# A change to a kernel

A Trainium2 kernel in raw Bass. Each change is traced through the code before it is run; then its result is given, and at the end why.

## The inputs

From the reference program:

~~~python
D_MODEL = 1024
BATCH = 1
SEQ = 128
DEPTH = 2
DEC_BATCH = 1
DEC_SEQ = 512
PAST_LEN = 128
GRID_W = 64
N_MIXERS = 2
N_MLA_LAYERS = (DEPTH + 1) // 2
N_NAT_LAYERS = DEPTH // 2
MLA_HEADS = 16
MLA_NOPE_DIM = 64
MLA_ROPE_DIM = 32
MLA_V_DIM = 64
MLA_Q_LORA = 384
MLA_KV_LORA = 256
MLA_IN_DIM = MLA_Q_LORA + MLA_KV_LORA + MLA_ROPE_DIM
MLA_SCALE = (MLA_NOPE_DIM + MLA_ROPE_DIM) ** -0.5
ROPE_THETA = 10000.0
NAT_HEADS = 16
NAT_HEAD_DIM = D_MODEL // NAT_HEADS
NAT_SCALE = NAT_HEAD_DIM ** -0.5
WIN_H = 8
WIN_W = 16
Q_COLS = WIN_W
K_COLS = 2 * WIN_W
N_COL_BLOCKS = GRID_W // Q_COLS
N_EXPERTS = 16
N_GROUPS = 4
EXPERTS_PER_GROUP = N_EXPERTS // N_GROUPS
TOPK_GROUPS = 1
TOP_K = 2
D_EXPERT = 256
Q_BLOCK = 128
NORM_EPS = 1e-6
NEG_INF = -1e30
kernel_name = 'hybrid_mla_natten_grouped_moe_diffusion_step'
~~~

The reference program's inputs, by name, type and shape:

~~~text
x_prompt: float32 [1, 128, 1024]
x_sample: float32 [1, 512, 1024]
cache_mla_ckv: float32 [1, 1, 128, 256]
cache_mla_krope: float32 [1, 1, 128, 32]
cache_nat_k: float32 [1, 1, 128, 16, 64]
cache_nat_v: float32 [1, 1, 128, 16, 64]
c: float32 [1, 1024]
c_ctx: float32 [1024]
w_ada: float32 [2, 1024, 6144]
b_ada: float32 [2, 6144]
norm_mix: float32 [2, 1024]
norm_ffn: float32 [2, 1024]
norm_final: float32 [1024]
mla_w_in: float32 [1, 1024, 672]
mla_q_norm: float32 [1, 384]
mla_w_uq: float32 [1, 384, 1536]
mla_kv_norm: float32 [1, 256]
mla_w_ukv: float32 [1, 256, 2048]
mla_w_o: float32 [1, 1024, 1024]
nat_w_qkv: float32 [1, 1024, 3072]
nat_rpb: float32 [1, 16, 15, 31]
nat_w_o: float32 [1, 1024, 1024]
w_router: float32 [1024, 16]
router_bias: float32 [16]
moe_w_gate: float32 [2, 16, 1024, 256]
moe_w_up: float32 [2, 16, 1024, 256]
moe_w_down: float32 [2, 16, 256, 1024]
~~~

## The kernel

This version passes the check below. Parts that the changes do not touch are left out, as marked.

~~~python
from contextlib import ExitStack
import numpy as np
import concourse.bass as bass
from concourse import mybir
F32 = mybir.dt.float32
I32 = mybir.dt.int32
U32 = mybir.dt.uint32
ALU = mybir.AluOpType
ACT = mybir.ActivationFunctionType
AXX = mybir.AxisListType.X
P = 128
D = 1024
KD = D // P
NT = 5
CTX = 4
# ... lines 16 to 19 left out
NOPE, ROPE, VD = 64, 32, 64
QD = NOPE + ROPE
# ... lines 22 to 24 left out
NAT_SCALE = 64.0 ** -0.5
E, G4, DE = 16, 4, 256
EPS = 1e-6
NEG = -1e30
# ... lines 29 to 98 left out
def build(nc, a, o):
    with ExitStack() as ctx:
        def sem(name):
            return ctx.enter_context(nc.semaphore(name))
        def sb(name, n, parts=P, dt=F32):
            return ctx.enter_context(nc.sbuf_tensor(name, [parts, n], dt))
# ... lines 105 to 107 left out
        HT = sb("ht", KD * TOK)
# ... lines 109 to 123 left out
        PS = ctx.enter_context(nc.psum_tensor("PS", [P, 8 * 512], F32))
# ... lines 125 to 130 left out
        def row(i):
            return R[:, i * D:(i + 1) * D]
        def w_place(slot, n):
            return R[:, 0:n] if slot == 3 else X[:, 0:n] if slot == 4 else W[:, slot * 4096:slot * 4096 + n]
        def w_(slot, k, n):
            return w_place(slot, k * n).rearrange("p (k n) -> p k n", k=k)
# ... lines 137 to 141 left out
        def bank(b, n=512, at=0):
            return PS[:, b * 512 + at:b * 512 + at + n]
        hT = HT[:, :].rearrange("p (k t) -> p k t", k=KD)
        OT = hT
        HB = [big(7296 + i * D, D) for i in range(NT)]
        HM = [big(5120 + i * D, D) for i in range(NT)]
        tmpw = [big(13824 + i * 512, 512) for i in range(2)]
# ... lines 149 to 162 left out
        kT = big(5120, 5120, KD)
# ... lines 164 to 237 left out
        r_g = sem("gates_in")
        m_acc = sem("ada_sums_on_dve")
        m_mm, m_b, m_cp, m_st, m_tr, m_md = (sem(f"ada_{n}") for n in ("products", "bias_in", "rows", "stored", "transposed", "columns"))
        w_in = [sem(f"w_in{i}") for i in range(5)]
        w_half = sem("w_in3_second_half")
        g_mm, g_ea, g_ed = (sem(f"products_{x}") for x in ("done", "taken_act", "taken_dve"))
        AT_MM = {"win": 0, "uq": 10, "wo0": 42, "vproj": 52, "wo1": 62}
        AT_EA = {"win": 0, "uq": 5, "vproj": 21}
        AT_ED = {"win": 0, "uq": 5, "wo0": 21, "vproj": 31, "wo1": 32}
        l_sd, l_rs, l_n, l_tr, l_ta, l_td, l_rope, l_qr, k_rc = (sem(n) for n in (
            "lat_sqrt", "lat_rstd", "lat_normed", "lat_transposed", "lat_T_act", "lat_T_dve",
            "k_rope_ready", "q_rope_ready", "krope_copied"))
        a_s, a_mx, a_ex, a_ri, a_pt, a_pa, a_pd, a_pv, a_o, a_rc = (sem(f"att_{n}") for n in (
            "scores", "max", "exp", "rinv", "pT", "pT_act", "pT_dve", "pv", "oT", "rinv_column"))
        k_mm, k_ea, k_ed, q_mm, q_ea = (sem(n) for n in ("kT_done", "kT_act", "kT_dve", "qT_done", "qT_act"))
        ORDER = (CTX, 0, 1, 2, 3)
        NW = H // 2 * NT
        QK = tuple(range(8, 16)) + tuple(range(8))
        ADA_QK = (2, 4, 6, 9, 11)
# ... lines 257 to 262 left out
        qk_mm, qk_ea = sem("qkT_done"), sem("qkT_act")
        kc_in, kc_tr, kc_ta = sem("natcache_in"), sem("kc_ko_transposed"), sem("kcT_kout_act")
# ... lines 265 to 289 left out
        SLOTS_ = [[0, 1, 2, 3, 0, 1, 2, 0, 2] + [0, 1] * 4 + [0, 1] + [2] * 4,
# ... lines 291 to 309 left out
        def w_slot(what, l=0, j=0):
            g = 0 if (what, l, j) in LOADS[0] else 1
            n = LOADS[g].index((what, l, j))
            return SLOTS_[g][n], w_rank(g, n)
        def products_done(what, l, j):
            if what == "ada" and l and j > 4:
                return m_acc, 16 * (j - 4)
            if what == "ada":
                return m_mm, l * 12 + (FRONT.index(j) if l * 12 + j < 4 else j) + 1
            if what == "ukv":
                return k_mm, H // 2
            if what == "uq":
                return g_mm, AT_MM["uq"] + (j + 1) * 10
            if what == "qkv" and j < 4:
                return qk_mm, 4 * (QK.index(4 * j) // 4 + 1)
            return g_mm, AT_MM["vproj" if what == "qkv" else what] + 2 * NT - 1 + j % 2
        def last_in(slot, g, n):
            every = [(i, x) for y in range(2) for i, x in zip(SLOTS_[y], LOADS[y])]
            return [x for i, x in every[:n + g * len(SLOTS_[0])] if i == slot][-1]
        def w_wait(eng, what, l=0, j=0):
            slot, r = w_slot(what, l, j)
            eng.wait_ge(w_in[slot], 16 * (r + 1))
            return slot
        def mla_blocks(w, par):
            n = blocks_of(0, w) + par
            dst = PTm[w % 2][:, par * 640:par * 640 + n * P].rearrange("p (c r n) -> p c r n", r=2, n=64)
            src = PS[:, (4 + 2 * par) * 512:(6 + 2 * par) * 512].rearrange("p (r c n) -> p c r n", r=2, n=64)
            return dst, src[:, 0:n]
        def nat_blocks(w, r):
            n = 2 * blocks_of(1, w) + 1
            dst = PTn[w % 2][:, 0:n * P].rearrange("p (c r n) -> p c r n", r=2, n=64)[:, :, r]
            return dst, bank(4 + r, n * 64).rearrange("p (c n) -> p c n", n=64)
        def rinv_row(l, w):
            n = blocks_of(l, w)
            return PTm[w % 2][:, 640 + n * P:768 + n * P] if l == 0 else PTn[w % 2][:, n * P:(n + 1) * P]
        def rinv_spread(l, w):
# ... lines 346 to 351 stand in the diff
        @block.sync
        def _(sp):
            sp.dma_start(vecs[0:16, :], a["cond"]).then_inc(s_vec, 16)
            sp.dma_start(const[:, :], a["const"][:, 0:NCONST]).then_inc(s_const, 16)
            def static_load(g, n):
                src = source(*LOADS[g][n])
                slot = SLOTS_[g][n]
                if w_rank(g, n):
                    sp.wait_ge(*products_done(*last_in(slot, g, n)))
                if slot == 3:
                    half = src.shape[1] // 2
                    sp.dma_start(R[:, 0:half], src[:, 0:half]).then_inc(w_in[slot], 16)
                    sp.dma_start(R[:, half:2 * half], src[:, half:]).then_inc(w_half, 16)
                else:
                    sp.dma_start(w_place(slot, src.shape[1]), src).then_inc(w_in[slot], 16)
            for n in range(len(LOADS[0])):
# ... lines 368 to 370 left out
                if LOADS[0][n] == ("ada", 1, 0):
                    sp.wait_ge(q_mm, H)
                    sp.dma_start(GU[0], a["gu"][0][EXPERT[0]]).then_inc(u_in[0], 16)
                    sp.wait_ge(a_o, NW)
# ... lines 375 to 383 left out
            for l in range(DEPTH):
# ... lines 385 to 392 left out
                if l == 1:
                    for h in range(4, H, 2):
                        sp.wait_ge(a_mx, 2 * NW + 10 * (h // 2 - 1))
                        bias_in_head(h)
                        bias_in_head(h + 1)
                    sp.wait_ge(a_o, 2 * NW)
# ... lines 399 to 458 left out
        def _(pool):
# ... lines 460 to 464 left out
            def spread(dst, l, cond, m, sm):
                pool.dma_start(dst, bass.AP(modD.tensor, ((l * 2 + cond) * 48 + m) * P, [[0, P], [1, D]])).then_inc(sm, 16)
# ... lines 467 to 484 left out
            def mod_rows(i):
                pool.wait_ge(m_cp, i + 1)
# ... lines 487 to 510 left out
            pool.wait_ge(g_ea, AT_EA["win"] + 5)
            pool.wait_ge(g_ed, AT_ED["win"] + 5)
            pool.dma_start(o["krope"], lat[:, CTX, QL + KVL:IN_DIM]).then_inc(s_out, 16)
# ... lines 514 to 528 left out
            pool.tensor_copy(krw[:, 5, :], lat[:, CTX, QL + KVL:IN_DIM]).then_inc(l_rope, 1)
            pool.wait_ge(l_n, 10)
            pool.dma_start(o["ckv"], lat[:, CTX, QL:QL + KVL]).then_inc(s_out, 16)
            pool.wait_ge(s_out, 32)
            pool.nop().then_inc(l_qr, 1)
            pool.wait_ge(g_ea, AT_EA["uq"] + 10)
            pool.wait_ge(g_ed, AT_ED["uq"] + 10)
# ... lines 536 to 538 left out
            pool.nop().then_inc(l_qr, 1)
# ... lines 540 to 547 left out
            def attention_1():
# ... lines 549 to 563 left out
                pool.wait_ge(kc_ta, 2)
                pool.dma_start(o["k"], kout).then_inc(ko_out, 16)
                pool.wait_ge(ko_out, 16)
                for j in range(2):
                    pool.wait_ge(g_ea, AT_EA["vproj"] + 9)
                    pool.wait_ge(g_ed, AT_ED["vproj"] + 1)
# ... lines 570 to 573 left out
                pool.dma_start(o["v"], nv[:, CTX, :]).then_inc(s_out, 16)
# ... lines 575 to 577 left out
            for l in range(DEPTH):
# ... lines 579 to 581 left out
                pool.wait_ge(a_o, NW * (l + 1))
# ... lines 583 to 643 left out
        def _(pe):
            def transpose(dst, src, n=P):
                return pe.transpose(dst, src, const[0:n, C_ID:C_ID + n])
# ... lines 647 to 651 left out
            def ada(l, j):
                i = l * 12 + (FRONT.index(j) if l * 12 + j < 4 else j)
                if i >= 2:
                    pe.wait_ge(m_cp, i if 4 <= i <= 16 else i - 1)
                if 13 <= i < 16:
                    pe.wait_ge(m_md, col_rank(i))
                slot = w_wait(pe, "ada", l, j)
# ... lines 659 to 666 left out
            def ada_summed(j):
                i = 12 + j
                pe.wait_ge(m_cp, i - 1)
                pe.wait_ge(m_acc, 16 * (i - 16))
                for c in range(2):
                    pick = const[:, C_PICK + c:C_PICK + c + 2]
                    for g in range(4):
                        ins = pe.matmul(PS[32 * g:32 * g + 2, ada_out_at(i):ada_out_at(i) + P], pick,
                                        acc[c][:, g * P:(g + 1) * P], start=(c == 0), stop=(c == 1))
                ins.then_inc(m_mm, 1)
            def mod_transpose(i):
                pe.wait_ge(m_cp, i + 1)
                if col_rank(i) >= 2:
                    pe.wait_ge(m_md, col_rank(i) - 1)
                transpose(PS[:, mod_at(i):mod_at(i) + P], modrow[:, :]).then_inc(m_tr, 1)
# ... lines 682 to 741 left out
            def first_rows(l, tiles, halves=(0, 1)):
                for t in tiles:
                    pe.wait_ge(rr_hot, 7 * l + t + 1)
                    for b in halves:
                        pe.wait_ge(n_hd, 2 * hrow(f"f{l}", t) + b + 1)
                        if t == 0:
                            pe.wait_ge(g_ed, AT_ED[f"wo{l}"] + 2 * NT - 1 + b)
# ... lines 749 to 758 left out
            def gemm_unit(name, u, n, ks, lhs, rhs, done=None):
                if name == "vproj" and u >= 4:
                    pe.wait_ge(g_ea, AT_EA[name] + u - 2)
                elif u >= 2:
                    if u % 2 == 0:
                        pe.wait_ge(g_ea, AT_EA[name] + u // 2)
                    else:
                        pe.wait_ge(g_ed, AT_ED[name] + u // 2)
# ... lines 767 to 804 left out
            w = [w_(w_wait(pe, "win", 0, j), KD, 336) for j in range(1)]
            for u, (t, j) in enumerate(WIN):
                if u == 2:
                    w.append(w_(w_wait(pe, "win", 0, 1), KD, 336))
                pe.wait_ge(n_ta, NT + (1, 1, 2, 2, 3)[t])
                pe.wait_ge(n_td, NT + (1, 1, 2, 2, 3)[t])
                gemm_unit("win", u, 336, KD, lambda k: hT[:, k, t * P:(t + 1) * P], lambda k: w[j][:, k, :])
                if u in (4, 5, 7, 9):
                    lat_transposes((4, 5, 7, 9).index(u))
            for j in range(2):
                w = w_(w_wait(pe, "uq", 0, j), 3, 768)
                for n in range(2):
                    for t in range(NT):
                        u = (j * 2 + n) * NT + t
                        if u == 0:
                            pe.wait_ge(g_ea, AT_EA["win"] + 5)
                        if u == 1:
                            pe.wait_ge(g_ed, AT_ED["win"] + 5)
                        if u <= 4:
                            pe.wait_ge(l_ta, t + 1)
                        gemm_unit("uq", u, 384, 3, lambda k: cqT[:, k, t * P:(t + 1) * P], lambda k: w[:, k, n * 384:(n + 1) * 384])
# ... lines 826 to 829 left out
                        if u == 13:
# ... lines 831 to 833 left out
                            for kt in range(6):
                                ins = transpose(PS[0:ROPE, kt * P:(kt + 1) * P], krw[:, kt, :])
                            ins.then_inc(l_tr, 1)
            wkv = w_(w_wait(pe, "ukv"), 2, 2048).rearrange("p k (h c) -> p k h c", h=H)
            def k_heads(p, b0=4):
                for n0, n1, b in ((0, 512, b0), (512, 768, b0 + 1)):
                    for k in range(2):
                        for par in range(2):
# ... lines 842 to 866 stand in the diff
                    ada(0, 4 + p)
                if i in (3, 4) and p + 1 < H // 2:
                    pe.wait_ge(a_pa, w - 1)
                    q_head(2 * p + i - 1)
            def mla_scores(w):
                p, i = divmod(w, NT)
                t = ORDER[i]
# ... lines 874 to 884 stand in the diff
                    if t < CTX:
                        pe.matmul(bank(2 * par), lhs, kTh[h % 4][0:QD, 0:512], start=True, stop=True)
                        if par == 0 and w >= 3:
                            pe.wait_ge(a_o, w - 2)
                        ins = pe.matmul(bank(2 * par + 1, P), lhs, kTh[h % 4][0:QD, 512:640], start=True, stop=True)
                    else:
                        ins = pe.matmul(bank(2 * par, P), lhs, kTh[h % 4][0:QD, 640:768], start=True, stop=True)
                    ins.then_inc(a_s, 1)
            def rinv_rows(l, w, at):
                pe.wait_ge(a_ri, NW * l + w + 1)
                return transpose_halves(PS, spread_rinv[l][:, w % 2 * P:(w % 2 + 1) * P], at)
            def mla_pT(w):
                blocks = blocks_of(0, w)
                for par in range(2):
                    at = (4 + 2 * par) * 512
                    if par and w % NT == 0:
                        pe.wait_ge(m_cp, 5 + w // NT)
# ... lines 902 to 904 left out
                    for c in range(blocks):
                        ins = transpose_halves(PS, Pm[w % 2][par][:, c * P:(c + 1) * P], at + c * 64)
# ... lines 907 to 909 left out
            def mla_pv(w):
# ... lines 911 to 914 left out
                pe.wait_ge(a_o, w)
# ... lines 916 to 918 left out
                for c, kt in blocks:
                    for par in range(2):
                        h = 2 * p + par
                        at = par * 640 + c * P
                        ins = pe.matmul(pv_at(0, w)[64 * par:64 * par + 64],
# ... lines 924 to 929 stand in the diff
                    nxt = p + 1 < H // 2
                    if i == 2 and nxt:
                        pe.wait_ge(a_pa, w - 1)
                        k_heads(p + 1)
# ... lines 934 to 937 left out
                    if i in (3, 4) and nxt:
                        pe.wait_ge(q_ea, 2 * p + i)
                if 1 <= w <= NW:
# ... lines 941 to 958 stand in the diff
                            if t and j == 1 and k == 2:
# ... lines 960 to 966 stand in the diff
                        if j == 0 and t:
                            if l == 0:
                                mod_transpose(11 + t)
# ... lines 970 to 986 left out
            def moe(l):
                trips = None
                def rows_T(par, gi):
                    pe.wait_ge(e_gi[l][par], gi)
                    for c in range(KD):
                        ins = transpose(bank(3, P, c * P), gat[par][:, c * P:(c + 1) * P])
                    ins.then_inc(e_tr[l], 1)
                def gateup(b, w_in_, w_ready, rows_ready, between=None):
# ... lines 995 to 997 left out
                    w = GU[b].rearrange("p (k n) -> p k n", k=KD)
                    for k in range(KD):
                        if k == 2 and between is not None:
                            between()
                        ins = pe.matmul(bank(0), gatT[:, k, :], w[:, k, :], start=(k == 0), stop=(k == KD - 1))
# ... lines 1003 to 1048 left out
            def last_part(l, t):
                if l == 0 and t == 3:
                    pe.wait_ge(m_cp, 17)
# ... lines 1052 to 1059 left out
            def v_unit(u):
                t, j = WIN[u]
                gemm_unit("vproj", u, 512, KD, lambda k: hT[:, k, t * P:(t + 1) * P], lambda k: wv[j][:, k, :])
            x_transposes("m1", 0)
            x_transposes("m1", 1)
            wv = [w_(w_wait(pe, "qkv", 0, 4), KD, 512)]
            for u, (t, j) in enumerate(WIN):
                if u == 2:
                    wv.append(w_(w_wait(pe, "qkv", 0, 5), KD, 512))
# ... lines 1069 to 1076 left out
                    last_part(0, 4)
                if u in (5, 8):
                    ada_summed(5 + (5, 8).index(u))
            pe.wait_ge(kc_in, 32)
# ... lines 1081 to 1106 stand in the diff
                if w >= 2:
                    pe.wait_ge(a_mx, 2 * NW + 2 * w - 2)
                    if (w - 2) % NT == 0:
                        pe.wait_ge(a_ex, 2 * NW + 2 * w - 2)
                at = 2 * (w % 2)
                half = [slice(64 * par, 64 * par + 64) for par in range(2)]
                if t < CTX:
                    for par in range(2):
                        pe.matmul(bank(at + par, LOCAL), qT[half[par], p, t * P:(t + 1) * P], kT[half[par], p, KEY0[t]:KEY0[t] + LOCAL],
                                  start=True, stop=True)
                for par in range(2):
                    lhs = qT[half[par], p, t * P:(t + 1) * P]
                    if t < CTX:
                        ins = pe.matmul(bank(at + par, P, LOCAL), lhs, kcT[half[par], p, :], start=True, stop=True)
# ... lines 1121 to 1126 stand in the diff
                    pe.wait_ge(a_pd, NW + w)
                blocks = blocks_of(1, w)
                for par in range(2):
                    at = 4 * 512 + par * (blocks + 1) * 64
# ... lines 1131 to 1133 left out
                    for c in range(blocks):
                        ins = transpose_halves(PS, Pn[w % 3][par][:, c * P:(c + 1) * P], at + c * 64)
                    ins.then_inc(a_pt, 1)
            def nat_pv(w):
# ... lines 1138 to 1141 left out
                if w >= 2:
                    pe.wait_ge(a_o, NW + w - 1)
                vals = [[nv[:, 0], nv[:, 1], nvc], [nvs[:, 0], nvs[:, 1], nvc], [nvs[:, 1], nvs[:, 2], nvc],
                        [nv[:, 2], nv[:, 3], nvc], [nv[:, 4]]][t]
                for c, v in enumerate(vals):
                    for par in range(2):
                        h = 2 * p + par
                        at = (par * (len(vals) + 1) + c) * P
                        ins = pe.matmul(pv_at(1, w)[64 * par:64 * par + 64],
# ... lines 1151 to 1169 stand in the diff
        @block.scalar
        def _(act):
            chain = [0]
            def link(ins):
# ... lines 1174 to 1176 left out
            def rms(s, t):
                i = NORMS.index(s)
                ss, sd = (st[:, n + 5 * i:n + 5 * i + 5] for n in (0, 25))
                link(act.activation((HM if s == "m1" else HB)[t], x_(t), ACT.Square, accum_out=ss[:, t:t + 1]))
                act.activation(sd[:, t:t + 1], ss[:, t:t + 1], ACT.Sqrt, scale=1.0 / D, bias=const[:, C_EPS:C_EPS + 1]).then_inc(n_sd, 1)
            def warm(func):
                act.activation(st[:, 140:141], const[:, C_EPS:C_EPS + 1], func)
            def f_stage(l):
# ... lines 1185 to 1188 left out
                def columns(t):
                    act.wait_ge(n_tr, turned(s, 2 * t + 1))
                    act.activation(hT[:, 0:4, t * P:(t + 1) * P], bank(0).rearrange("p (c n) -> p c n", c=4), ACT.Copy).then_inc(n_ta, 1)
# ... lines 1192 to 1195 left out
                def parts(t):
                    act.wait_ge(rr_lt, NT * l + t + 1)
                    act.activation(lgT[t % 2], bank(3, P, t % 2 * P), ACT.Copy).then_inc(rr_lc, 1)
                warm(ACT.Sqrt)
                for t in range(NT):
                    if t:
# ... lines 1202 to 1205 left out
                        warm(ACT.Sqrt)
# ... lines 1207 to 1229 left out
            for t in range(NT + 1):
# ... lines 1231 to 1233 left out
                if t >= 1:
                    v = t - 1
                    act.wait_ge(n_tr, v + 1)
                    act.activation(hT[:, 0:4, v * P:(v + 1) * P], bank(2 * (v % 2)).rearrange("p (c n) -> p c n", c=4), ACT.Copy).then_inc(n_ta, 1)
# ... lines 1238 to 1248 left out
            def k_half(p, b=4):
                act.wait_ge(k_mm, p + 1)
                act.activation(kTh[2 * p % 4][0:NOPE, :], PS[0:NOPE, b * 512:b * 512 + 768], ACT.Copy).then_inc(k_ea, 1)
            def q_out(h, b=4):
                act.wait_ge(q_mm, h + 1)
                act.activation(qTh[h % 4][0:QD, :], PS[0:QD, b * 512:b * 512 + 640], ACT.Copy).then_inc(q_ea, 1)
            def lat_out(u):
                act.wait_ge(g_mm, AT_MM["win"] + u + 1)
                t, j = WIN[u]
                act.activation(lat[:, t, j * 336:(j + 1) * 336], bank(4, 336), ACT.Copy).then_inc(g_ea, 1)
            def lat_rms(t):
                act.wait_ge(g_ea, AT_EA["win"] + (2, 2, 3, 4, 5)[t])
                act.wait_ge(g_ed, AT_ED["win"] + (1, 2, 3, 4, 5)[t])
                at = 80 + 2 * t
                link(act.activation(junk, lat[:, t, 0:QL], ACT.Square, scale=QL ** -0.5, accum_out=st[:, at:at + 1]))
                link(act.activation(junk[:, 0:KVL], lat[:, t, QL:QL + KVL], ACT.Square, scale=KVL ** -0.5, accum_out=st[:, at + 1:at + 2]))
                act.activation(st[:, at + 10:at + 12], st[:, at:at + 2], ACT.Sqrt, bias=const[:, C_EPS:C_EPS + 1]).then_inc(l_sd, 1)
            def cq_out(t):
                n = t if t < CTX else 5
                act.wait_ge(l_tr, n + 1)
                act.activation(cqT[:, :, t * P:(t + 1) * P], bank(2 * (n % 2), QL).rearrange("p (c n) -> p c n", c=3), ACT.Copy).then_inc(l_ta, 1)
            def q_store(u):
                act.wait_ge(g_mm, AT_MM["uq"] + u + 1)
                n, t = divmod(u, NT)
                act.activation(q[:, t, n * 384:(n + 1) * 384], bank(4, 384), ACT.Copy, scale=MLA_SCALE).then_inc(g_ea, 1)
# ... lines 1274 to 1293 left out
            act.wait_ge(l_qr, 1)
            act.wait_ge(k_rc, 2)
            for i in (0, 2):
                act.activation(kTh[i][NOPE:QD, :], PS[0:ROPE, 0:768], ACT.Copy).then_inc(k_rc, 1)
            for u in range(14, 20, 2):
                q_store(u)
            act.wait_ge(s_toepd, 16)
# ... lines 1301 to 1306 stand in the diff
            def exp(l, w, par, dst, src, sign):
                g = NW * l + w
                act.wait_ge(a_mx, 2 * g + par + 1)
                if w >= 2:
                    act.wait_ge(a_ri, g - 1)
                at = 2 * (w % 2) + par
                act.activation(dst, src, ACT.Exp, scale=sign, bias=st[:, 100 + at:101 + at], accum_out=st[:, 104 + at:105 + at]).then_inc(a_ex, 1)
            def rinv_out(w):
# ... lines 1315 to 1317 left out
                act.activation(*rinv_spread(1, w), ACT.Copy).then_inc(a_ri, 1)
            def pT_out(l, w, dst, src):
                g = NW * l + w
                act.wait_ge(a_pt, 2 * g + 1 + l)
# ... lines 1322 to 1328 stand in the diff
                p, i = divmod(w, NT)
                nxt = p + 1 < H // 2
                if w < NW:
                    if i == 2 and nxt:
# ... lines 1333 to 1343 left out
            def moe(l):
                def rows_T(ready, b=3):
                    act.wait_ge(e_tr[l], ready)
                    act.activation(gatT[:, 0:4, :], bank(b).rearrange("p (c n) -> p c n", c=4), ACT.Copy).then_inc(e_ta[l], 1)
# ... lines 1348 to 1362 left out
                warm(ACT.Sqrt)
# ... lines 1364 to 1373 left out
            def v_out(u):
                act.wait_ge(g_mm, AT_MM["vproj"] + u + 1)
                t, j = WIN[u]
                act.activation(nv[:, t, j * 512:(j + 1) * 512], bank(4 + u % 2), ACT.Copy).then_inc(g_ea, 1)
            for t in range(NT + 1):
# ... lines 1379 to 1381 left out
                if t >= 1:
                    v = t - 1
                    act.wait_ge(n_tr, turned("m1", v + 1))
                    for k in range(4):
                        ins = act.activation(hT[:, k, v * P:(v + 1) * P], bank(2 * (v % 2), P, k * P), ACT.Identity,
                                             scale=mod[:, 1, v // CTX, k:k + 1], bias=mod[:, 0, v // CTX, k:k + 1])
                    ins.then_inc(n_ta, 1)
                if t == 3:
                    v_out(0)
            for u in range(2, 10):
# ... lines 1392 to 1406 stand in the diff
                if 1 <= w <= NW:
                    rinv_out(w - 1)
                if w < NW:
                    i = w % NT
                    for par in range(2):
                        buf = Pn[w % 3][par]
                        if i:
                            exp(1, w, par, buf, buf, -1.0)
                        else:
# ... lines 1416 to 1421 stand in the diff
        @block.vector
        def _(dve):
            chain = [0]
            def link(ins):
# ... lines 1426 to 1428 left out
            def tt(dst, x, y, op):
                return dve.tensor_tensor(dst, x, y, op)
            def rstd(s, t):
                i = NORMS.index(s)
# ... lines 1433 to 1435 left out
            def norm_fin():
                i = NORMS.index("fin")
# ... lines 1438 to 1447 left out
            def mod_copy(i):
# ... lines 1449 to 1453 left out
                dve.tensor_copy(modrow[:, :], PS[:, ada_out_at(i):ada_out_at(i) + P]).then_inc(m_cp, 1)
            def mod_columns(i):
# ... lines 1456 to 1461 left out
                dst = mod[:, j // 2, :, k0:k0 + 4]
# ... lines 1463 to 1468 left out
            def ada_sums(i):
                w = w_(w_wait(dve, "ada", 1, i - 12), KD, 512)
# ... lines 1471 to 1480 left out
            def ada_rows(i):
# ... lines 1482 to 1491 left out
                ins.then_inc(m_cp, 1)
# ... lines 1493 to 1504 left out
            def x_columns(v):
                dve.wait_ge(n_tr, v + 1)
                dve.tensor_copy(hT[:, 4:8, v * P:(v + 1) * P], bank(2 * (v % 2) + 1).rearrange("p (c n) -> p c n", c=4)).then_inc(n_td, 1)
# ... lines 1508 to 1541 left out
            def k_half(p, b=4):
                dve.wait_ge(k_mm, p + 1)
                dve.tensor_copy(kTh[(2 * p + 1) % 4][0:NOPE, :], PS[NOPE:2 * NOPE, b * 512:b * 512 + 768]).then_inc(k_ed, 1)
            def lat_out(u):
                dve.wait_ge(g_mm, AT_MM["win"] + u + 1)
                t, j = WIN[u]
                dve.tensor_copy(lat[:, t, j * 336:(j + 1) * 336], bank(5, 336)).then_inc(g_ed, 1)
            def lat_norm(t):
# ... lines 1550 to 1555 left out
                dve.wait_ge(g_ea, AT_EA["win"] + (2, 2, 3, 4, 5)[t])
# ... lines 1557 to 1562 left out
            def q_store(u):
                dve.wait_ge(g_mm, AT_MM["uq"] + u + 1)
                n, t = divmod(u, NT)
                dve.tensor_scalar(q[:, t, n * 384:(n + 1) * 384], bank(5, 384), MLA_SCALE, None, ALU.mult).then_inc(g_ed, 1)
# ... lines 1567 to 1586 left out
            dve.wait_ge(l_qr, 1)
            dve.wait_ge(l_tr, 7)
            for i in (1, 3):
                dve.tensor_copy(kTh[i][NOPE:QD, :], PS[0:ROPE, 0:768]).then_inc(k_rc, 1)
# ... lines 1591 to 1593 left out
            for u in range(1, 12, 2):
                if u == 9:
                    k_half(0, 0)
                dve.wait_ge(g_mm, AT_MM["uq"] + 20 + u + 1)
                kt, n = divmod(u, 2)
                dve.tensor_copy(mv[:, kt, n * 512:(n + 1) * 512], bank(5)).then_inc(g_ed, 1)
# ... lines 1600 to 1611 left out
            def pT_out(l, w, dst, src):
                g = NW * l + w
                dve.wait_ge(a_pt, 2 * g + 2)
                if w >= 2:
                    dve.wait_ge(a_o, g - 1)
                dve.tensor_copy(dst, src).then_inc(a_pd, 1)
            def o_out(l, w):
# ... lines 1619 to 1621 left out
                tt(OT[:, p, t * P:(t + 1) * P], pv_at(l, w), rinv_row(l, w), ALU.mult).then_inc(a_o, 1)
            for w in range(NW + 2):
                p, i = divmod(w, NT)
                if w < NW:
# ... lines 1626 to 1628 left out
                    for par in range(2):
# ... lines 1630 to 1635 left out
                        dve.tensor_reduce(st[:, at:at + 1], bank(2 * par, n), AXX, ALU.max, negate=True).then_inc(a_mx, 1)
# ... lines 1637 to 1658 left out
            def f_stage(l):
                s = f"f{l}"
                i = NORMS.index(s)
# ... lines 1662 to 1680 left out
                rank = bank(7, 80).rearrange("p (t e) -> p t e", t=NT)
                total = bank(2, E, E)
                def reduce(dst, src, op):
                    return dve.tensor_reduce(dst, src, AXX, op)
# ... lines 1685 to 1691 stand in the diff
                def h_scaled(t, j):
                    if j == 0:
                        rstd(s, t)
                        if t == 0:
# ... lines 1696 to 1698 left out
                    return dve.scalar_tensor_tensor(out=HB[t][:, n], in0=x_(t)[:, n], scalar=rs[:, t:t + 1], in1=row(t // CTX)[:, n],
                                                    op0=ALU.mult, op1=ALU.mult)
                def h_shifted(t, j):
                    n = slice(j * 512, (j + 1) * 512)
                    tt(HB[t][:, n], HB[t][:, n], row(2 + t // CTX)[:, n], ALU.add).then_inc(n_hd, 1)
# ... lines 1704 to 1707 left out
                def columns(t):
                    dve.wait_ge(n_tr, turned(s, 2 * t + 2))
                    dve.tensor_copy(hT[:, 4:8, t * P:(t + 1) * P], bank(1).rearrange("p (c n) -> p c n", c=4)).then_inc(n_td, 1)
# ... lines 1711 to 1713 left out
                def logits_out(t):
                    dve.wait_ge(rr_lg, NT * l + t + 1)
                    dve.scalar_tensor_tensor(out=sc[:, t, :], in0=bank(6, E, t * E), scalar=rs[:, t:t + 1], in1=lbias[:, t // CTX],
                                             op0=ALU.mult, op1=ALU.add).then_inc(rr_ls, 1)
                def choose(t):
# ... lines 1719 to 1721 left out
                    link(tt(bi[:, t, :], sc[:, t, :], rbias, ALU.add))
# ... lines 1723 to 1725 left out
                    link(tt(even, other, mine, ALU.is_equal))
                    tt(ahead[:, :, :, 0:4], other, mine, ALU.is_gt)
                    link(tt(ahead[:, :, :, 4:8], even, rk[:, K_TIE:K_TIE + 16].rearrange("p (i j) -> p i j", j=4).unsqueeze(1).to_broadcast([P, G4, 4, 4]),
# ... lines 1729 to 1741 left out
                    elif t == NT - 1:
                        ins.then_inc(rr_m, 1)
                        dve.wait_ge(rr_m, (NT + 1) * (l + 1))
                        tt(upto_M[t], upto_M[t - 1], M[:, t, :], ALU.add).then_inc(rr_tot, 1)
                    else:
                        link(ins)
                        tt(upto_M[t], upto_M[t - 1], M[:, t, :], ALU.add).then_inc(rr_m, 1)
# ... lines 1749 to 1858 left out
            def moe(l):
# ... lines 1860 to 1862 left out
                def acts(gate, ready, free):
                    dve.wait_ge(e_sg[l], ready)
                    tt(sig, sig, bank(0, DE), ALU.mult).then_inc(e_ga[l], 1)
# ... lines 1866 to 1873 left out
                def gate_rows(token, first, second):
                    tok = token.bitcast(U32)
                    dve.tensor_scalar(rs_[:, 120:121], tok, float(CTX * P), None, ALU.is_lt)
                    dve.tensor_scalar(rs_[:, 121:122], tok, float(CTX * P), None, ALU.is_ge).then_inc(e_gr[l], 1)
                    dve.wait_ge(e_gr[l], first)
                    dve.tensor_scalar(grow, row(4), rs_[:, 120:121], None, ALU.mult).then_inc(e_gr[l], 1)
                    dve.wait_ge(e_gr[l], second)
                    dve.scalar_tensor_tensor(out=grow, in0=row(5), scalar=rs_[:, 121:122], in1=grow, op0=ALU.mult, op1=ALU.add).then_inc(e_gr[l], 1)
                def y_out(ready, gates, par, free):
# ... lines 1883 to 1887 left out
                    tt(yb[par][:, 512:], bank(2), grow[:, 512:], ALU.mult).then_inc(e_yd[l], 1)
# ... lines 1889 to 1925 left out
            def x_sum(l, t):
                dve.wait_ge(c_part, NT * l + t + 1)
                dve.wait_ge(c_in[t], 16 * (l + 1))
                tt(x_(t), x_(t), part_at(l, t), ALU.add).then_inc(c_sum, 1)
# ... lines 1930 to 1933 left out
            def v_out(u):
                dve.wait_ge(g_mm, AT_MM["vproj"] + u + 1)
                t, j = WIN[u]
                dve.tensor_copy(nv[:, t, j * 512:(j + 1) * 512], bank(5)).then_inc(g_ed, 1)
# ... lines 1938 to 1957 left out
            for w in range(NW + 3):
                if w < NW:
                    p, i = divmod(w, NT)
                    t = ORDER[i]
                    for par in range(2):
# ... lines 1963 to 1968 left out
                        if t < CTX:
# ... lines 1970 to 1975 left out
                            dve.tensor_tensor_reduce(out=Pn[w % 3][par].rearrange("p (k a) -> p k a", a=ROWS),
                                                     in0=bank(2 * (w % 2) + par, 384).rearrange("p (k a) -> p k a", a=ROWS), in1=bias,
                                                     scale=1.0, scalar=-3 * NEG, op0=ALU.add, op1=ALU.min, accum_out=neg).then_inc(a_mx, 1)
                        else:
                            dve.tensor_reduce(neg, bank(2 * (w % 2) + par, P), AXX, ALU.min).then_inc(a_mx, 1)
# ... lines 1981 to 2032 left out
    ins = {n[3:]: nc.dram_tensor(n, v.shape, F32, kind="ExternalInput").ap() for n, v in arrays.items()}
# ... lines 2034 to 2041 left out
~~~

## The check

Each version is built for the chip and then run in the instruction-level simulator with its race detector on. The run must end, and the outputs must be finite and agree with the reference within bounds. A version can fail by a data race, a semaphore race, a deadlock, NaN or inf, wrong values, a read of memory that it has not written, or a refusal by the build. The simulator fills memory that was never written with NaN and refuses most reads of bytes that still belong to an earlier tile.

## Change 1, to the kernel above

~~~diff
--- before.py
+++ after.py
@@ -346,6 +346,10 @@
             at = 108 + 2 * (w % 2)
             dst = spread_rinv[l][:, w % 2 * P:(w % 2 + 1) * P].rearrange("p (x n) -> p x n", x=2)
             return dst, st[:, at:at + 2].unsqueeze(2).to_broadcast([P, 2, 64])
+        def out_bank(t, j):
+            return 0 if (t, j) == (0, 0) else 4 + j
+        def qk_bank(n):
+            return (2, 0)[n % 2] if n < 14 else (4, 6)[n % 2]
         def pv_at(l, w):
             return PS[:, PV:PV + P] if l == 0 else bank(6 + w % 2, P)
         block = ctx.enter_context(nc.Block())
@@ -842,25 +846,26 @@
                             ins = pe.matmul(PS[64 * par:64 * par + 64, b * 512:b * 512 + n1 - n0], wkv[:, k, 2 * p + par, 0:NOPE],
                                             ckvT[:, k, n0:n1], start=(k == 0), stop=(k == 1))
                 ins.then_inc(k_mm, 1)
+            def q_head(h, b=4):
+                for t in range(NT):
+                    ins = transpose(PS[0:QD, b * 512 + t * P:b * 512 + (t + 1) * P], q[:, t, h * QD:(h + 1) * QD])
+                ins.then_inc(q_mm, 1)
             for kt in range(6):
                 for n in range(2):
                     if (kt, n) == (4, 0):
                         k_heads(0, 0)
+                    if (kt, n) == (5, 1):
+                        pe.wait_ge(l_qr, 2)
+                        q_head(0, 2)
                     gemm_unit("uq", 20 + kt * 2 + n, 512, 2, lambda k: ckvT[:, k, kt * P:(kt + 1) * P],
                               lambda k: wkv[:, k, n * 8:(n + 1) * 8, NOPE:])
-            def q_head(h, b=4):
-                for t in range(NT):
-                    ins = transpose(PS[0:QD, b * 512 + t * P:b * 512 + (t + 1) * P], q[:, t, h * QD:(h + 1) * QD])
-                ins.then_inc(q_mm, 1)
-            pe.wait_ge(l_qr, 2)
-            q_head(0, 2)
-            pe.wait_ge(g_ea, AT_EA["uq"] + 16)
-            pe.wait_ge(g_ed, AT_ED["uq"] + 16)
-            q_head(1)
             pe.wait_ge(k_rc, 4)
-            pe.wait_ge(q_ea, 1)
             def mla_between(w):
                 p, i = divmod(w, NT)
+                if w == 0:
+                    pe.wait_ge(g_ea, AT_EA["uq"] + 16)
+                    pe.wait_ge(g_ed, AT_ED["uq"] + 16)
+                    q_head(1)
                 if i == (1 if p else 0):
                     if w:
                         pe.wait_ge(a_pd, w - 1)
@@ -874,11 +879,13 @@
                 if i == 0:
                     pe.wait_ge(k_ea, p + 1)
                     pe.wait_ge(k_ed, p + 1)
-                    pe.wait_ge(q_ea, 2 * p + 2)
+                    pe.wait_ge(q_ea, 2 * p + (2 if p else 1))
                 for par in range(2):
                     h = 2 * p + par
                     if par:
                         mla_between(w)
+                        if w == 0:
+                            pe.wait_ge(q_ea, 2)
                     if w >= 1:
                         pe.wait_ge(a_ex, 2 * (w - 1) + par + 1)
                     lhs = qTh[h % 4][0:QD, t * P:(t + 1) * P]
@@ -924,6 +931,11 @@
                                         mv[:, kt, h * VD:(h + 1) * VD], PTm[w % 2][:, at:at + P],
                                         start=(c == 0), stop=(c == len(blocks) - 1))
                 ins.then_inc(a_pv, 1)
+            def out_step(l, t, j, k):
+                slot = w_wait(pe, f"wo{l}", 0, j) if (t, k) == (0, 0) else w_slot(f"wo{l}", 0, j)[0]
+                if j == 0 and t < CTX and k == KD - 1:
+                    pe.wait_ge(a_o, NW * (l + 1) - 3 + t)
+                return pe.matmul(bank(out_bank(t, j)), OT[:, k, t * P:(t + 1) * P], w_(slot, KD, 512)[:, k, :], start=(k == 0), stop=(k == KD - 1))
             for w in range(NW + 2):
                 if w < NW:
                     p, i = divmod(w, NT)
@@ -941,18 +953,20 @@
                     mla_pT(w - 1)
                 if w >= 2:
                     mla_pv(w - 2)
+                if w == NW:
+                    out_step(0, 0, 0, 0)
             def out_projection(l):
                 name = f"wo{l}"
                 s = f"f{l}"
-                w = [w_(w_wait(pe, name, 0, j), KD, 512) for j in range(2)]
-                pe.wait_ge(a_o, NW * (l + 1))
+                if l:
+                    pe.wait_ge(a_o, NW * 2 - 1)
                 router_columns(l)
                 for t in range(NT):
                     for j in range(2):
                         u = 2 * t + j
                         if u >= 2:
                             pe.wait_ge(g_ed, AT_ED[name] + u - 1)
-                        for k in range(KD):
+                        for k in range((1, 2)[l] if u == 0 else 0, KD):
                             if t and j == 0 and k == 4:
                                 row_transposes(l, t - 1, 0)
                                 row_transposes(l, t - 1, 1)
@@ -960,7 +974,7 @@
                                 logits(l, t - 1)
                             if t >= 2 and j == 1 and k == 6:
                                 counts(l, t - 2)
-                            ins = pe.matmul(bank(4 + j), OT[:, k, t * P:(t + 1) * P], w[j][:, k, :], start=(k == 0), stop=(k == KD - 1))
+                            ins = out_step(l, t, j, k)
                         ins.then_inc(g_mm, 1)
                         if u == 0:
                             shift_logits(l)
@@ -1081,26 +1095,6 @@
             for c in range(KD):
                 ins = transpose(bank(0, P, c * P), kcr[:, c * P:(c + 1) * P])
             ins.then_inc(kc_tr, 1)
-            for n, u in enumerate(QK):
-                if n % 4 == 0:
-                    w = w_(w_wait(pe, "qkv", 0, u // 4), KD, 512)
-                if n == 1:
-                    pe.wait_ge(kc_ta, 1)
-                if n >= 2:
-                    pe.wait_ge(qk_ea, n - 1)
-                b = (2, 0)[n % 2]
-                m = u % 4
-                for n0, n1, bb in ((0, 512, b), (512, 640, b + 1)):
-                    for k in range(KD):
-                        ins = pe.matmul(bank(bb, n1 - n0), w[:, k, m * P:(m + 1) * P], hT[:, k, n0:n1], start=(k == 0), stop=(k == KD - 1))
-                ins.then_inc(qk_mm, 1)
-                if n in ADA_QK:
-                    ada_summed(7 + ADA_QK.index(n))
-                if n == 8:
-                    pe.wait_ge(qk_ea, 8)
-                    for c in range(KD):
-                        ins = transpose(bank(4, P, c * P), kT[:, c, 512:640])
-                    ins.then_inc(kc_tr, 1)
             def nat_scores(w):
                 p, i = divmod(w, NT)
                 t = ORDER[i]
@@ -1121,6 +1115,36 @@
                     else:
                         ins = pe.matmul(bank(at + par, P), lhs, kT[half[par], p, 512:640], start=True, stop=True)
                     ins.then_inc(a_s, 1)
+            for n, u in enumerate(QK):
+                if n % 4 == 0:
+                    w = w_(w_wait(pe, "qkv", 0, u // 4), KD, 512)
+                if n == 1:
+                    pe.wait_ge(kc_ta, 1)
+                if 2 <= n < 14:
+                    pe.wait_ge(qk_ea, n - 1)
+                if n == 14:
+                    pe.wait_ge(kc_ta, 2)
+                    pe.wait_ge(g_ea, AT_EA["vproj"] + 9)
+                    pe.wait_ge(g_ed, AT_ED["vproj"] + 1)
+                if n == 15:
+                    pe.wait_ge(m_cp, 24)
+                    pe.wait_ge(qk_ea, 14)
+                    nat_scores(0)
+                b = qk_bank(n)
+                m = u % 4
+                for n0, n1, bb in ((0, 512, b), (512, 640, b + 1)):
+                    if (n, n0) == (15, 512):
+                        nat_scores(1)
+                    for k in range(KD):
+                        ins = pe.matmul(bank(bb, n1 - n0), w[:, k, m * P:(m + 1) * P], hT[:, k, n0:n1], start=(k == 0), stop=(k == KD - 1))
+                ins.then_inc(qk_mm, 1)
+                if n in ADA_QK:
+                    ada_summed(7 + ADA_QK.index(n))
+                if n == 8:
+                    pe.wait_ge(qk_ea, 8)
+                    for c in range(KD):
+                        ins = transpose(bank(4, P, c * P), kT[:, c, 512:640])
+                    ins.then_inc(kc_tr, 1)
             def nat_pT(w):
                 if w >= 1:
                     pe.wait_ge(a_pa, NW + w)
@@ -1151,19 +1175,22 @@
                                         v[:, h * VD:(h + 1) * VD], PTn[w % 2][:, at:at + P],
                                         start=(c == 0), stop=(c == len(vals) - 1))
                 ins.then_inc(a_pv, 1)
-            pe.wait_ge(qk_ea, 16)
-            pe.wait_ge(kc_ta, 2)
-            pe.wait_ge(g_ea, AT_EA["vproj"] + 9)
-            pe.wait_ge(g_ed, AT_ED["vproj"] + 1)
             for w in range(NW + 3):
-                if w < NW:
+                if 2 <= w < NW:
                     nat_scores(w)
+                if w == 2:
+                    pe.wait_ge(qk_ea, 15)
                 if w == 3:
+                    pe.wait_ge(qk_ea, 16)
                     pe.wait_ge(vs_in, 192)
                 if 2 <= w < NW + 2:
                     nat_pT(w - 2)
                 if w >= 3:
                     nat_pv(w - 3)
+                if w == NW - 1:
+                    pe.wait_ge(a_mx, 4 * NW - 2)
+                if w in (NW - 1, NW):
+                    out_step(1, 0, 0, w - NW + 1)
             out_projection(1)
             moe(1)
             last_part(1, 4)
@@ -1301,6 +1328,8 @@
             for u in range(0, 12, 2):
                 if u == 8:
                     k_half(0, 0)
+                if u == 10:
+                    warm(ACT.Exp)
                 act.wait_ge(g_mm, AT_MM["uq"] + 20 + u + 1)
                 kt, n = divmod(u, 2)
                 act.activation(mv[:, kt, n * 512:(n + 1) * 512], bank(4), ACT.Copy).then_inc(g_ea, 1)
@@ -1322,7 +1351,6 @@
                 if w >= 2:
                     act.wait_ge((a_pv, a_o)[l], g - 1)
                 act.activation(dst, src, ACT.Copy).then_inc(a_pa, 1)
-            warm(ACT.Exp)
             q_out(0, 2)
             q_out(1)
             for w in range(NW + 1):
@@ -1392,15 +1420,18 @@
                 v_out(u)
             act.wait_ge(kc_tr, 1)
             act.activation(kcT[:, :, :], bank(0, D).rearrange("p (c n) -> p c n", c=KD), ACT.Copy).then_inc(kc_ta, 1)
-            for n in range(16):
+            def qk_out(n):
                 act.wait_ge(qk_mm, n + 1)
                 u = QK[n]
                 dst = qT[:, u, :] if u < 8 else kT[:, u - 8, :]
-                act.activation(dst, bank((2, 0)[n % 2], 640), ACT.Copy, scale=-NAT_SCALE if u < 8 else 1.0).then_inc(qk_ea, 1)
+                act.activation(dst, bank(qk_bank(n), 640), ACT.Copy, scale=-NAT_SCALE if u < 8 else 1.0).then_inc(qk_ea, 1)
+            for n in range(15):
+                if n == 14:
+                    warm(ACT.Exp)
+                qk_out(n)
                 if n == 8:
                     act.wait_ge(kc_tr, 2)
                     act.activation(kout, bank(4, D), ACT.Copy).then_inc(kc_ta, 1)
-            warm(ACT.Exp)
             for w in range(NW + 2):
                 if w >= 2:
                     pT_out(1, w - 2, *nat_blocks(w - 2, 0))
@@ -1416,6 +1447,8 @@
                             if w >= 3:
                                 act.wait_ge(a_pt, 2 * NW + 2 * w + par - 5)
                             exp(1, w, par, buf[:, 0:P], bank(2 * (w % 2) + par, P), -1.0)
+                if w == 1:
+                    qk_out(15)
             f_stage(1)
             moe(1)
             norm_fin()
@@ -1685,7 +1718,7 @@
                 def x_half(t, j):
                     u = 2 * t + j
                     dve.wait_ge(g_mm, AT_MM[f"wo{l}"] + u + 1)
-                    tt(tmpw[j], bank(4 + j), row(4 + t // CTX)[:, j * 512:(j + 1) * 512], ALU.mult).then_inc(g_ed, 1)
+                    tt(tmpw[j], bank(out_bank(t, j)), row(4 + t // CTX)[:, j * 512:(j + 1) * 512], ALU.mult).then_inc(g_ed, 1)
                     dve.wait_ge(g_ed, AT_ED[f"wo{l}"] + u + 1)
                     xs = x_(t)[:, j * 512:(j + 1) * 512]
                     tt(xs, xs, tmpw[j], ALU.add).then_inc(x_rdy, 1)
~~~

### Trace

1. Hunks in order.
 - `out_bank`, `qk_bank`: new PSUM bank maps.
 - `q_head` is defined earlier and `q_head(0, 2)` (banks 2-3) moves before unit (5,1). `q_head(1)` (banks 4-5) moves into `mla_between(0)`. The waits on `g_ea`, `g_ed` and `q_ea` move too.
 - `mla_scores`: the `q_ea` wait becomes 1 at p=0, then 2 before par 1.
 - `out_step`: matmul with a per-tile `a_o` wait. It is called once at `w == NW` in layer 0, with bank 0.
 - `out_projection`: the full `a_o` wait goes; unit 0 starts at k=1 or 2.
 - QK loop: moved below `nat_scores`. n=14 uses banks 4-5 and n=15 banks 6-7; `nat_scores(0)` and `nat_scores(1)` run inside n=15.
 - NAT loop: `qk_ea` waits of 15 and 16, and `out_step(1,0,0,0)` and `(1,0,0,1)`.
 - ACT: `warm(ACT.Exp)` moved twice; `qk_out(15)` after w=1.
 - DVE: `x_half` reads `out_bank`.

2. Early `q_head(0, 2)`. Does q hold its final bytes? `pe.wait_ge(l_qr, 2)` travels with it, and the pool's second `l_qr` follows `AT_EA["uq"] + 10` and `AT_ED["uq"] + 10`, which is all 20 units. Those stores need only PE units already issued, so no cycle appears. The concurrent traffic uses banks 0-1 (`k_heads(0, 0)`, `k_half(0, 0)`) and 4-5 (mv units); banks 2-3 are separate.

3. `mla_scores(0)`. Par 0 needs `qTh[0]`, covered by `q_ea` 1, and bank 0, covered by `k_ea` and `k_ed` 1; `k_rc` 4 stays. `mla_between(0)` then waits for `g_ea` and `g_ed` at uq+16 (10 q units plus 6 mv units on each engine), so banks 4-5 are empty before `q_head(1)`. ACT's order is `q_out(0, 2)`, `q_out(1)`, then the loop, and `q_out(1)` needs only `q_mm` 2. Par 1 waits for `q_ea` 2, which covers both `qTh[1]` and ACT's read of banks 2-3.

4. Could `ada(0, 4)`, now issued before the `q_ea` 2 wait, collide with ACT's read of banks 4-5? `ada_out_at` is left out. For later trips ada waits on `a_pd`, which guards DVE's par 1 blocks in banks 6-7, and `mla_pT` waits on `m_cp` before par 1 only. Those printed waits place ada in 6-7, not 4-5.

5. Layer 0 `out_step(0, 0, 0, 0)` at w=40. Bank 0 last held scores(39) par 0, read by DVE's max and ACT's exp. PE has just issued `mla_pT(39)`, which transposes the exp output `Pm`; its wait is in lines 902-904, left out, but it has to cover that exp. The operand OT[:,0,tile 0] comes from `o_out(0, 1)`, and `mla_pv(38)` waited for `a_o` 38. Between here and unit 0, `mla_pv(39)` writes PV. Scores fill bank 0 with 512 columns, and the `a_o` wait before the bank 1 matmul points to bank 1. `first_mm` clears only its own bank, so the partial sum survives PV.

6. Per-tile `a_o`. `ORDER` is (4,0,1,2,3), so head pair 7 is w=35..39: tile 4 is w=35, tile 0 w=36, tile 3 w=39. Tile t needs `a_o` 37+t, and `NW * (l + 1) - 3 + t` gives 37, 38, 39, 40. For k<7 the pairs up to 6 end at `a_o` 35, already passed. Tile 4 follows tile 3's wait. j=1 follows j=0 on PE.

7. Skipped k. Layer 0 does k=0 early and `range(1, 8)` later. Layer 1 does k=0 at w=39 and k=1 at w=40, then `range(2, 8)`. Each term appears once, and `start` falls on the k=0 call. For j=1, `(t, k) == (0, 0)` still performs `w_wait`.

8. Does anything reuse bank 0 before `x_half(0, 0)` reads it? `row_transposes(l, 0)` writes banks 0-1 in tile 1, after `wait_ge(g_ed, AT_ED + 1)`, which is that read. DVE's last PV read precedes it in its strict FIFO queue. `router_columns` is left out; its bank cannot be confirmed. In layer 1 it now waits for `a_o` 79, which frees bank 6 (w=38). Layer 0 already has `a_o` 39 from `mla_pv(39)`.

9. Units 2 and up use banks 4-5. Unit 4 waits for `g_ed` +3, the read of unit 2's bank 4. Unit 1 meets bank 5 after the final pT copies, which precede the final pv.

10. QK n=14 in banks 4-5. Earlier users are V units (`g_ea` vproj+9, `g_ed` vproj+1) and the kout transposes (`kc_ta` 2). All three waits stand before it. n=12 sits in bank 2 and n=13 in bank 0.

11. n=15 in banks 6-7. `m_cp` 24 covers i=23, the last ada row set. Could DVE be unable to produce it before `nat_scores(0)`? `ada_summed(11)`, i=23, is issued at n=11 and already waits for `m_cp` 22, so DVE runs through i=21 before any NAT score. The placement of the last two row sets is in left-out lines; the printed lines show no block.

12. `nat_scores(0)` writes banks 0-1 and `nat_scores(1)` banks 2-3. `qk_ea` 14 covers the copies of n=12 and n=13, all of kT (n=0..7) and qT[0] (n=8). kcT is covered by `kc_ta`. The n=15 accumulation in 6-7 is in other banks, and its n0=512 half opens bank 7 only after the scores.

13. ACT: 15 `qk_out` calls, then w=0 and w=1 exps, then `qk_out(15)`. PE issues all of n=15 without needing those exps. At w=2 PE waits for `a_ex` 82 (w=0) and `qk_ea` 15, freeing banks 4-5 for `nat_pT(0)`; ACT's `pT_out(1, 0)` comes after `qk_out(15)`. At w=3, `qk_ea` 16 frees bank 6 for `nat_pv(0)`. qT[7] is first read at w=35. No cycle.

14. New overlap: Pn writes for w=0 and 1 may run beside the n=15 matmuls reading hT and a W slot. The Pn addresses are left out. OT, which is hT, is not written until after a pv, later on PE.

15. Layer 1 `out_step` at w=39. Bank 0 last held w=38 scores (even w). DVE's max for w=38 ends at `a_mx` 80+78=158, and `4 * NW - 2` is 158. ACT reads SBUF there, since 38 % 5 = 3. Scores(39) use banks 2-3, pT 4-5, pv 6-7. OT k=0 is w=1 and k=1 is w=6, both long counted.

16. wo0 must not wait for the finish of attention: the `a_o` NW wait in the sync stream stands after the loads of wo0 and ada(1,0), and the wo0 slots depend on layer 0 ada products. For wo1 the load's place relative to `sp.wait_ge(a_o, 2 * NW)` is in left-out lines; if it came afterwards, w=39 would hang. Nothing printed puts it there.

17. `warm` only loads a table and writes st[:,140]. Copies after it stay valid, since the Trainium skill says copy is in every set.

18. Forecast: the printed dependencies close. The riskiest new access is the long-open bank 0 sum, closed by `pe.wait_ge(a_mx, 4 * NW - 2)` in layer 1 and by the exp-dependent `mla_pT(39)` in layer 0. The remaining doubts are `router_columns`, Pn aliasing and the wo1 load order. A pass is expected.

Verdict before the run: it passes the check (chance of passing: 77 in 100).

### Result

The version passed the check. It also gave the right result on a Trainium2 chip.

## Why change 1 passed

A near version failed with a data race:

~~~text
PsumBankConflict: PSUM bank conflict (core 0): PE WRITE(PS) and the earlier DVE READ(PS) both use PSUM bank 6, partitions 0-31, and nothing orders them: the earlier instruction is DVE instruction #1155 and engine PE is only synchronized with DVE instructions through #1154.
Prior Instruction I-12045 : DVE TensorTensor wait:S[att_pv]>=79 out=[dt.float32@ht_set+4736:[[5120, 128], [1, 128]]] in=[dt.float32@PS_set+3072:[[4096, 128], [1, 128]], dt.float32@weights_set+6784:[[12288, 128], [1, 128]]] op=AluOpType.mult  update:S[att_oT]++1
[cut]
~~~

From that version to this one:

~~~diff
--- before.py
+++ after.py
@@ -959,4 +959,6 @@
                 name = f"wo{l}"
                 s = f"f{l}"
+                if l:
+                    pe.wait_ge(a_o, NW * 2 - 1)
                 router_columns(l)
                 for t in range(NT):
~~~

The easiest place to break is the entry to `out_projection(1)`. The old code held PE there with `pe.wait_ge(a_o, NW * (l + 1))`, which is 80 in layer 1, before `router_columns(l)`. The change moves the attention wait into `out_step`, per tile. Tile 0 waits only for 77, and only at its last k.

In layer 1 `pv_at` alternates banks 6 and 7, so w=38 is in bank 6. DVE reads it after `att_pv` 79 and raises `a_o` to 79. PE's last earlier wait is in `nat_pv(39)`: `NW + w - 1` = 78.

Without a further wait, PE's next write to bank 6 is unordered with that read. The message says so: the DVE multiply waiting for `att_pv` 79 is #1155, and PE is synchronized only through #1154. The PE instruction is not named; it is likely in `router_columns(1)` or `shift_logits(1)`, whose bodies are left out. The logits do lie in bank 6.

The added `pe.wait_ge(a_o, NW * 2 - 1)` is 79 and closes exactly that read. Layer 0 needs no such line: `mla_pv(39)` waits for 39 and its products lie at `PV`.

The rule comes from the message and agrees with the Trainium skill's PSUM page: two engines on one bank and quadrant must be ordered.

The trace in hindsight. The forecast was right. Step 8 decided it: "In layer 1 it now waits for `a_o` 79, which frees bank 6 (w=38)", the very access of the near version's message. Step 18 ranked the bank 0 sum as riskiest, while the near failure was in bank 6.

Steps 4, 5, 8, 11, 14 and 16 rested partly on left-out lines: `ada_out_at`, the exp wait of `mla_pT`, `router_columns`, the last row sets, the Pn addresses and the wo1 load. The pass settles the doubts about a hang and about races in the simulator; the separate chip run gave the right result.

To carry over. When one wait for all of a phase is split into per-tile waits on the data, list the PSUM banks that the next phase writes and check that each bank's last reader is still waited for before the first write.
